# Transformer block: gated convolution, dilated attention and gated feed-forward, split-precision matmuls

A Trainium2 kernel in Tile, and a series of changes to it. Each change is traced through the code, then its result is given.

The kernel runs a 1024-token block whose matrix products work on F32R high and low parts; many of them go through `winograd`, which works on quarter blocks of the weights. TensorE carries the main stream of products, and `tick` advances background generators and timed steps for splits, loads and stores. Attention walks 12 pairs of group and head pair, eight blocks each, in steps: `att_s` forms scores and a row minimum, `att_e` the exponentials and their sums, `att_t` the transposes and `att_p` the products with the values. Large SBUF tiles come from tag "b" with `NSLOT` slots, while tags "d" and "c" hold staging tiles and half tiles; values, and the statistics and outputs of groups 0 and 1, pass through DRAM tiles. Tile derives the semaphores from the accesses in code order and gives each tile its slot at its first write.

## The inputs

The reference program's inputs, by name, type and shape:

~~~text
x: float32 [1, 1024, 1024]
rel_bias_table: float32 [32, 24]
g_pre_mix: float32 [1, 1024]
w_in: float32 [1, 1024, 8704]
b_glu: float32 [1, 2048]
w_dw: float32 [1, 31, 1024]
b_dw: float32 [1, 1024]
g_conv_ln: float32 [1, 1024]
b_conv_ln: float32 [1, 1024]
w_conv_out: float32 [1, 1024, 1024]
b_conv_out: float32 [1, 1024]
w_attn_out: float32 [1, 512, 1024]
w_mix_out: float32 [1, 1024, 1024]
g_post_mix: float32 [1, 1024]
g_pre_ffn: float32 [1, 1024]
w_ffn_in: float32 [1, 1024, 5632]
w_ffn_out: float32 [1, 2816, 1024]
g_post_ffn: float32 [1, 1024]
~~~

## The kernel

This version passes the check below. Parts that the changes do not touch are left out, as marked.

~~~python
from contextlib import ExitStack
from collections import deque
import math
import concourse.bass as bass
import concourse.tile as tile
from concourse import mybir
from concourse._compat import with_exitstack
F32 = mybir.dt.float32
F32R = mybir.dt.float32r
AF = mybir.ActivationFunctionType
OP = mybir.AluOpType
AX = mybir.AxisListType
T = 1024
D = 1024
KT = 8
H = 512
FF = 2816
FT = FF // 128
TAPS = 31
DILS = (1, 4, 8)
SPAN = 128
NEG = -1e30
RMS_EPS = 1e-6
ROOT = 1 / 32
LN_EPS = 1e-5
RV, RU = 0.42, 0.8
LD, PC = 2, (18, 20, 26)
FIRST = 4
LATE = 1
EARLY = 1
PLAIN = 2
LAST = 5
NSLOT = 42
NRING = 3
NHALF = 11
C_PRE, C_BU, C_BG, C_DW, C_BDW = 0, 8, 16, 24, 24 + 8 * TAPS
C_GLN = C_BDW + 8
C_BLN, C_BCO, C_POST, C_PREF, C_POSTF = (C_GLN + 8 * (i + 1) for i in range(5))
NPAR = C_POSTF + 8
def f(ap):
    return ap.bitcast(F32)
class Build:
    def __init__(self, ctx, tc, aps):
        self.tc, self.nc = tc, tc.nc
        self.__dict__.update(aps)
        self.small = ctx.enter_context(tc.tile_pool(name="small", bufs=1))
        self.pool = ctx.enter_context(tc.tile_pool(name="big", bufs=1))
        self.pctx = None
        self.dram = ctx.enter_context(tc.tile_pool(name="dr", bufs=1, space=bass.MemoryType.DRAM))
        ctx.enter_context(tc.manual_schedule())
        self.uid = 0
        self.gens = []
        self.raw, self.hl, self.pieces, self.plan = {}, {}, deque(), {}
        self.jobs, self.sent, self.queued = [], 0, 0
        self.wsplit = self.nc.vector
    def slot(self, dt=F32, shape=None):
        self.uid += 1
        return self.pool.tile(shape or [128, 1024], dt, tag="b", bufs=NSLOT, name=f"b{self.uid}")
    def ring(self):
        self.uid += 1
        return self.pool.tile([128, 1024], F32, tag="d", bufs=NRING, name=f"d{self.uid}")
    def half(self, dt=F32):
        self.uid += 1
        return self.pool.tile([128, 512], dt, tag="c", bufs=NHALF, name=f"c{self.uid}")
    def banks(self, **tags):
        if self.pctx:
            self.pctx.close()
        self.pctx = ExitStack()
        self.uid += 1
        self.psum = self.pctx.enter_context(self.tc.tile_pool(
            name=f"ps{self.uid}", bufs=1, space=bass.MemoryType.PSUM, reuse_waits="tile"))
        self.tags = tags
    def bank(self, tag="g"):
        self.uid += 1
        return self.psum.tile([128, 512], F32, tag=tag, bufs=self.tags[tag], name=f"p{self.uid}")
    def tiny(self, n, tag, bufs):
        self.uid += 1
        return self.small.tile([128, n], F32, tag=tag, bufs=bufs, name=f"{tag}{self.uid}")
    def bg(self, g):
        e = [g, 0]
        self.gens.append(e)
        return e
    ticks, conv_sums = 0, False
    def later(self, n, step):
        self.plan.setdefault(self.ticks + n, []).append(step)
    def tick(self):
        self.ticks += 1
        for step in self.plan.pop(self.ticks, ()):
            step()
        if self.ticks % self.PIECE == 0 and self.pieces:
            self.one_piece()
        for e in list(self.gens):
            if e[1] > 0:
                e[1] -= 1
                continue
            try:
                e[1] = next(e[0]) or 0
            except StopIteration:
                self.gens.remove(e)
# ... lines 100 to 109 left out
    def first_sums(self, e):
        while self.T is None:
            next(e[0])
        self.sums = e
    def finish(self, e):
        if e in self.gens:
            for _ in e[0]:
                pass
            self.gens.remove(e)
    PIECE = 3
    def one_piece(self):
        self.pieces.popleft()[1]()
    def flush(self, i):
        while any(p[0] <= i for p in self.pieces):
            self.one_piece()
    def load_ahead(self, i):
        while self.sent < min(len(self.jobs), i + 1):
            j = self.sent
            src, n, kind = self.jobs[j]
            self.raw[j] = self.ring() if kind == "row1" else self.slot()
            self.nc.sync.dma_start(self.raw[j][:, :n], src)
            self.sent += 1
    def part(self, i, c):
        nc = self.nc
        n = self.jobs[i][1]
        s = slice(c * n // 2, (c + 1) * n // 2)
        if c == 0:
            self.hl[i] = (self.slot(F32R), self.slot(F32R))
        hi, lo = self.hl[i]
        r = self.raw[i]
        nc.scalar.copy(hi[:, s], r[:, s])
        (nc.vector if c == 0 else self.wsplit).tensor_tensor(lo[:, s], r[:, s], f(hi[:, s]), op=OP.subtract)
        if c == 1:
            del self.raw[i]
    def both(self, x):
        hi, lo = self.slot(F32R), self.slot(F32R)
        self.nc.scalar.copy(hi, x)
        self.wsplit.tensor_tensor(lo, x, f(hi), op=OP.subtract)
        return hi, lo
    def quarters(self, i, c):
        nc = self.nc
        if c == 0:
            self.hl[i] = {}
        o = self.hl[i]
        r1, r2 = self.raw[i - 1], self.raw[i]
        a11, a12, a21, a22 = r1[:, :H], r1[:, H:], r2[:, :H], r2[:, H:]
        add = self.wsplit.tensor_tensor
        l, r = slice(0, H), slice(H, 2 * H)
        if c == 0:
            h, w = self.both(r1)
            o["A11"], o["A12"] = (h[:, l], w[:, l]), (h[:, r], w[:, r])
        elif c == 1:
            self.s12 = self.ring()
            add(self.s12[:, l], a21, a22, op=OP.add)
            add(self.s12[:, r], self.s12[:, l], a11, op=OP.add)
        elif c == 2:
            h, w = self.both(self.s12)
            o["S1"], o["S2"] = (h[:, l], w[:, l]), (h[:, r], w[:, r])
        elif c == 3:
            self.s34 = self.slot()
            add(self.s34[:, l], a11, a21, op=OP.add)
            add(self.s34[:, r], self.s12[:, r], a12, op=OP.add)
            self.s12 = None
        elif c == 4:
            h, w = self.both(self.s34)
            o["S3"], o["S4"] = (h[:, l], w[:, l]), (h[:, r], w[:, r])
            self.s34 = None
        else:
            x = self.slot(F32R)
            nc.scalar.copy(x[:, l], a22)
            add(x[:, r], a22, f(x[:, l]), op=OP.subtract)
            o["A22"] = (x[:, l], x[:, r])
            del self.raw[i], self.raw[i - 1], self.hl[i]
    def queue_split(self, i):
        while self.queued < min(self.sent, i + 1):
            j = self.queued
            if self.jobs[j][2] == "row2":
                for c in range(3):
                    self.pieces.append((j, lambda j=j, c=c: self.quarters(j, c)))
            elif self.jobs[j][2] != "row1":
                for c in range(2):
                    self.pieces.append((j, lambda j=j, c=c: self.part(j, c)))
            self.queued += 1
    ahead = 0
    def weights(self, i):
        J = self.jobs
        def after(j):
            j += 1
            while j + 1 < len(J) and J[j + 1][2] in ("second", "row2"):
                j += 1
            return j
        j = after(i - 1) if i == 0 or J[i][2] not in ("second", "row2") else i
        j = after(j)
        j += self.ahead
        self.load_ahead(after(j))
        self.queue_split(j)
        self.flush(i)
        return self.hl.pop(i)
    def timed(self, now, then, load, split):
        self.load_ahead(now[-1])
        self.queue_split(now[-1])
        self.flush(now[-1])
        self.plan.setdefault(self.ticks + load, []).append(lambda: self.load_ahead(then[-1]))
        self.plan.setdefault(self.ticks + split, []).append(lambda: self.queue_split(then[-1]))
        return [self.hl.pop(i) for i in now]
    def pair(self, i):
        J = self.jobs
        self.load_ahead(i)
        self.queue_split(i)
        self.flush(i)
        n, t = i + 1, self.ticks
        todo = [(1, lambda: self.quarters(i, 3)), (8, lambda: self.quarters(i, 4)), (10, lambda: self.quarters(i, 5))]
        if n < len(J) and J[n][2] == "row1":
            todo += [(LD, lambda: self.load_ahead(n + 1))]
            todo += [(k, lambda c=c: self.quarters(n + 1, c)) for c, k in enumerate(PC)]
            if self.conv_sums:
                todo.append((22, self.channel_sum))
            self.queued = n + 2
        elif n < len(J):
            todo += [(3, lambda: self.load_ahead(n + 1)), (16, lambda: self.queue_split(n + 1))]
        for k, s in todo:
            self.plan.setdefault(t + k, []).append(s)
        return self.hl[i]
# ... lines 233 to 257 left out
    def winograd(self, W, T, f11, f12, f21, f22):
        nc = self.nc
        X, Z = self.bank(), self.bank()
# ... lines 261 to 265 left out
        Z = x1 = None
        self.prod(X, W["S2"], T["T2"], False, False)
        nc.scalar.copy(x2, X)
        V = self.bank()
# ... lines 270 to 284 left out
        V = x2 = None
# ... lines 286 to 289 left out
    def quarter_sums(self, B, blocks):
        nc = self.nc
        T = {n: [] for n in ("T1", "T2", "T3", "T4")}
        T["B11"], T["B21"], T["B22"] = blocks
        def keep(name, x):
            x = self.split(x, H)
            T[name].append((x[:, :H], x[:, H:]))
# ... lines 297 to 315 left out
    def rstd(self, acc, n, eps_col, gap=3):
# ... lines 317 to 325 left out
        nc.vector.reciprocal(rs[:, :nt], st[:, :nt])
        nc.vector.tensor_tensor(st[:, :nt], rs[:, :nt], rs[:, :nt], op=OP.mult)
        nc.vector.scalar_tensor_tensor(st[:, :nt], ps[:, :nt], eps_col, st[:, :nt], op0=OP.add, op1=OP.mult)
        nc.vector.tensor_scalar(st[:, :nt], st[:, :nt], -0.5, 1.5, op0=OP.mult, op1=OP.add)
        nc.vector.tensor_tensor(rs[:, :nt], rs[:, :nt], st[:, :nt], op=OP.mult)
        yield gap
        out = []
# ... lines 333 to 335 left out
                nc.tensor.transpose(pb[:, (t - b) * 128:(t - b + 1) * 128],
                                    rs[:, t:t + 1].to_broadcast([128, 128]), self.ident)
            out.append(pb)
        return out
    def consts(self):
        nc = self.nc
        self.ident = self.small.tile([128, 128], F32, name="ident")
        nc.gpsimd.dma_start(self.ident, self.p_ident)
        tab = self.small.tile([33, 24], F32, name="tab")
        nc.gpsimd.memset(tab[32:33, :], 1.0)
        nc.gpsimd.dma_start(tab[0:32, :], self.p_tab)
        self.tab = tab
        self.mean_col = self.small.tile([128, 1], F32, name="mean_col")
        nc.vector.memset(self.mean_col, 1.0 / D)
        self.eps_rms = self.small.tile([128, 1], F32, name="eps_rms")
        nc.vector.memset(self.eps_rms, RMS_EPS)
        self.eps_ln = self.small.tile([128, 1], F32, name="eps_ln")
        nc.vector.memset(self.eps_ln, LN_EPS)
        warm = self.tiny(1, "warm", 1)
        nc.scalar.activation(warm, self.eps_ln, AF.Square)
    def col(self, c):
        return self.par[:, c:c + 1]
    def bias_lines(self):
        nc = self.nc
        self.rep = []
        def load(g):
            oh = self.slot()
            nc.sync.dma_start(oh[0:33, :384], self.p_onehot[g])
            return oh
        nxt = load(0)
        yield 10
        for g in range(3):
# ... lines 368 to 373 left out
            line = self.dram.tile([8, 384], F32, name=f"line{g}")
            nc.sync.dma_start(line, oh[64:72, :384])
            rep = self.dram.tile([8, 128, 384], F32, name=f"rep{g}")
# ... lines 377 to 390 left out
    def start(self, jobs):
        nc = self.nc
        n = len(jobs)
        xs = [self.slot() for _ in range(KT)]
        for i in jobs:
            self.raw[i] = self.slot()
        self.sent = self.queued = jobs[-1] + 1
        self.gains = self.small.tile([128, 8], F32, name="gains")
        nc.scalar.dma_start(self.gains, self.p_par[:, C_PRE:C_PRE + 8])
        w = [(self.raw[i], self.jobs[i][0]) for i in jobs]
        nc.sync.dma_start(w[0][0][:, :256], w[0][1][:, :256])
        nc.sync.dma_start(xs[0][:, :H], self.xT[0][:, :H])
        nc.scalar.dma_start(xs[0][:, H:], self.xT[0][:, H:])
        self.consts()
        for x, d in w[1:]:
            nc.sync.dma_start(x[:, :256], d[:, :256])
        nc.sync.dma_start(xs[1], self.xT[1])
        for x, d in w:
            nc.sync.dma_start(x[:, 256:], d[:, 256:])
        w = x = None
        for kt in range(2, KT):
            nc.sync.dma_start(xs[kt], self.xT[kt])
        self.par = self.small.tile([128, NPAR], F32, name="par")
        nc.gpsimd.dma_start(self.par, self.p_par)
        banks = [[self.bank() for _ in range(2)] for _ in range(n)]
        W = [(self.slot(F32R), self.slot(F32R)) for _ in range(n)]
        self.hH, self.hL, acc = [], [], None
        def weight_parts(i, kt):
            s = slice(kt * 128, (kt + 2) * 128)
            wh, wl = W[i]
            nc.scalar.copy(wh[:, s], self.raw[jobs[i]][:, s])
            nc.vector.tensor_tensor(wl[:, s], self.raw[jobs[i]][:, s], f(wh[:, s]), op=OP.subtract)
# ... lines 423 to 486 left out
    def h_rhs(self, hf):
        s = slice(hf * H, (hf + 1) * H)
        return lambda kt: (self.hH[kt][:, s], self.hL[kt][:, s])
    def gate_out(self, j, sg, hf, ps, raw):
        nc = self.nc
        s = sg[:, hf * H:(hf + 1) * H]
# ... lines 493 to 495 left out
        nc.scalar.activation(s, ps, AF.Sigmoid, bias=self.col(C_BG + j))
    def glu_out(self, j, sg, hf, ps, raw):
        nc = self.nc
        s = sg[:, hf * H:(hf + 1) * H]
# ... lines 500 to 503 left out
        nc.vector.scalar_tensor_tensor(s, ps, self.col(C_BU + j), s, op0=OP.add, op1=OP.mult)
    def gate(self, j, job, raw=False):
        w = self.weights(job)
        sg = self.slot()
        for hf in range(2):
            self.gate_out(j, sg, hf, self.unit(w, self.h_rhs(hf), KT), raw)
        return sg
    def glu(self, j, job, sg, raw=False):
        w = self.weights(job)
        for hf in range(2):
            self.glu_out(j, sg, hf, self.unit(w, self.h_rhs(hf), KT), raw)
        return sg
    def lag(self, b, i):
        return self.col(C_DW + b * TAPS + i)
    def conv_consts(self):
        nc = self.nc
        self.nbu = self.small.tile([128, 8], F32, name="nbu")
        nc.vector.tensor_scalar(self.nbu, self.par[:, C_BU:C_BU + 8], -1.0, None, op0=OP.mult)
        w = self.par[:, C_DW:C_DW + 8 * TAPS].rearrange("p (b i) -> p b i", b=8)
        self.pairs = self.small.tile([128, 8, 15], F32, name="pairs")
        nc.vector.tensor_tensor(self.pairs, w[:, :, 0:30:2], w[:, :, 1:31:2], op=OP.add)
        self.bias2 = self.small.tile([128, 8], F32, name="bias2")
        nc.vector.tensor_scalar(self.bias2, self.par[:, C_BDW:C_BDW + 8], 2.0, None, op0=OP.mult)
    def conv(self):
# ... lines 528 to 530 left out
        def fetch(b):
            u = self.slot()
            nc.sync.dma_start(u, self.d_u[b])
            return u
# ... lines 535 to 541 left out
        for b in range(8):
# ... lines 543 to 549 left out
            A = [self.bank("cv") for _ in range(3)]
# ... lines 551 to 577 left out
            A = s = None
# ... lines 579 to 584 left out
            yield 1
    def channel_sum(self):
        if self.to_sum:
            self.nc.gpsimd.tensor_tensor(self.csum, self.csum, self.to_sum.popleft(), op=OP.add)
    @property
    def conv_gap(self):
        self.cg = (self.cg + 1) % len(self.CONV)
        return self.CONV[self.cg]
    cg, CONV = 0, (0, 1, 0, 0, 0, 1)
    def half_out(self, dst, hf, x):
        self.nc.sync.dma_start(dst[:, hf * H:(hf + 1) * H], x)
    HOLD = 5
    def hold(self, step):
        self.later(self.HOLD, step)
    def glu_pair(self, j, job):
        nc = self.nc
        s = [None, None]
        def sigmoid(x):
            nc.scalar.activation(x, x, AF.Sigmoid, bias=self.col(C_BG + j))
        def f11(z, x):
            nc.vector.tensor_tensor(x, z, x, op=OP.add)
            s[0] = x
            return lambda: sigmoid(x)
        def f22(x, v):
            nc.vector.scalar_tensor_tensor(v, x, self.nbu[:, j:j + 1], v, op0=OP.add, op1=OP.add)
            s[1] = v
# ... lines 611 to 624 left out
        self.winograd(self.pair(job), self.T, f11, f12, f21, f22)
    def gate_pair(self, dst, job):
        nc = self.nc
        def row1(hf):
            def g(z, x):
                nc.vector.tensor_tensor(x, z, x, op=OP.add)
                def rest():
                    nc.scalar.activation(x, x, AF.Sigmoid)
                    self.hold(lambda: self.half_out(dst[0], hf, x))
                return rest
            return g
        def f22(x, v):
            nc.vector.tensor_tensor(v, x, v, op=OP.add)
            def rest():
                nc.scalar.activation(v, v, AF.Sigmoid, scale=-1.0)
                self.hold(lambda: self.half_out(dst[1], 1, v))
            return rest
        def f21(x):
            o = self.half()
            nc.scalar.activation(o, x, AF.Sigmoid, scale=-1.0)
            self.hold(lambda: self.half_out(dst[1], 0, o))
        self.winograd(self.pair(job), self.T, row1(0), row1(1), f21, f22)
    def qk_pair(self, g, hp, job):
# ... lines 648 to 650 left out
        def perm(t):
            return t if dil == 1 else t.rearrange("p (c m) -> p m c", c=dil)
        def nat(t):
            return t if dil == 1 else t.rearrange("p (m c) -> p m c", c=dil)
        def out(dst, part, hf, t):
            d = dst[part * 128:part * 128 + 128]
            if dil == 1:
                self.half_out(d, hf, t)
            else:
                nc.sync.dma_start(d.rearrange("p (c h m) -> p c h m", c=dil, h=2)[:, :, hf],
                                  t.rearrange("p (c m) -> p c m", c=dil))
        def parts(y, hf, dst, scale):
            h = self.half(F32R)
            if scale is None:
# ... lines 665 to 669 left out
            def store():
                out(dst, 0, hf, f(h))
                out(dst, 1, hf, y)
            self.hold(store)
        def row1(hf):
            def g(z, x):
                y = self.half()
                nc.vector.tensor_tensor(perm(y), nat(z), nat(x), op=OP.add)
                return lambda: parts(y, hf, dk, None)
            return g
        def f22(x, v):
            y = self.half()
            nc.vector.tensor_tensor(perm(y), nat(x), nat(v), op=OP.add)
            return lambda: parts(y, 1, dq, 0.125)
# ... lines 684 to 687 left out
            def store():
                out(dq, 0, 0, f(h))
                out(dq, 1, 0, f(l))
            self.hold(store)
        self.winograd(self.pair(job), self.T, row1(0), row1(1), f21, f22)
    def stacks(self, g, hp):
        st = self.tiny(96, "stat", 3).rearrange("p (g u e) -> p g u e", g=3, u=8)
        return [g, hp, [[None] * 3, [None] * 3], None, st]
    def stack_load(self, p, i):
        nc = self.nc
        dk, dq = self.d_qk[p[0], p[1]]
        top, low = slice(0, 64), slice(64, 128)
        if i < 2:
            a, b = self.slot(F32R), self.slot(F32R)
            nc.sync.dma_start(f(a[top]), dq[i * 64:i * 64 + 64])
            nc.sync.dma_start(f(b[low]), dq[128 + i * 64:192 + i * 64])
            p[2][i][1:] = a, b
        elif i < 4:
            k = self.slot(F32R)
            for part, rows in enumerate((top, low)):
                e = part * 128 + (i - 2) * 64
                nc.sync.dma_start(f(k[rows]), dk[e:e + 64])
            p[2][i - 2][0] = k
        else:
            p[3] = self.bias_tile(p[0], p[1])
    def double(self, p, hf):
        s, top, low = slice(hf * H, (hf + 1) * H), slice(0, 64), slice(64, 128)
        for k, a, b in p[2]:
            self.nc.gpsimd.tensor_copy(a[low, s], f(a[top, s]))
            self.nc.gpsimd.tensor_copy(b[top, s], f(b[low, s]))
    def other_stats(self, p):
        for i in range(2):
            self.nc.sync.dma_start(p[4][:, i], self.d_st[i, p[1]].rearrange("(p u) e -> p u e", u=8))
    def others(self, hp):
        outs = [self.slot(), self.slot()]
        for i, o in enumerate(outs):
            self.nc.sync.dma_start(o.rearrange("p (u e) -> p u e", u=8),
                                   self.d_att[i, hp].rearrange("(p u) e -> p u e", u=8))
        return outs
    def values(self, g, hp):
        x = self.slot()
        src = self.d_v[g, hp]
        if g == 0:
            self.nc.sync.dma_start(x, src)
        elif g == 1:
            self.nc.sync.dma_start(x.rearrange("p (b f) -> p b f", b=2),
                                   src.rearrange("(b p c) e -> p b (c e)", b=2, c=4))
        else:
            self.nc.sync.dma_start(x, src.rearrange("(p u) e -> p (u e)", u=8))
        return x
    @staticmethod
    def place(g, u):
        return u % 2 * 4 + u // 2 if g == 1 else u
    def value_parts(self, x, i):
        v = self.slot(F32R)
        d = v.rearrange("p (t e c) -> p t e c", t=8, e=2)
        y = x[:, i * H:(i + 1) * H].rearrange("p (t c) -> p t c", t=8)
        self.nc.scalar.copy(d[:, :, 0], y)
        self.nc.gpsimd.tensor_tensor(d[:, :, 1], y, f(d[:, :, 0]), op=OP.subtract)
        return v
    def v(self, g, hg, now, then):
        nc = self.nc
        W = self.timed(now, then, 4, 16)
        def out(i, x):
            for e in range(2):
                if g == 0:
                    nc.sync.dma_start(self.d_v[g, 2 * hg + e][:, (i - 2) * 128:(i + 2) * 128], x[:, e * H:(e + 1) * H])
                    continue
                nc.sync.dma_start(self.d_v[g, 2 * hg + e].rearrange("(t p) c -> p t c", p=128)[:, i - 2:i + 2],
                                  x.rearrange("p (t e c) -> p t e c", t=4, e=2)[:, :, e])
            self.vn += i == 6
        for i in range(0, 8, 2):
            ps = self.bank()
            for e in range(2):
                t = slice((i + e) * 128, (i + e + 1) * 128)
                o = ps[:, e * 256:(e + 1) * 256]
                for kt in range(KT):
                    hi, lo = W[kt // 4]
                    s = slice((kt % 4) * 256, (kt % 4 + 1) * 256)
                    a, b = self.hH[kt][:, t], self.hL[kt][:, t]
                    nc.tensor.matmul(o, a, hi[:, s], start=kt == 0, stop=False)
                    self.beat()
                    nc.tensor.matmul(o, a, lo[:, s], start=False, stop=False)
                    self.beat()
                    nc.tensor.matmul(o, b, hi[:, s], start=False, stop=kt == KT - 1)
                    self.beat()
                    if kt % 2:
                        self.tick()
            if i % 4 == 0:
                x = self.ring()
            if g == 0:
                nc.scalar.copy(x.rearrange("p (e t c) -> p t e c", e=2, t=4)[:, i % 4:i % 4 + 2],
                               ps.rearrange("p (t e c) -> p t e c", t=2, e=2))
            else:
                nc.scalar.copy(x[:, (i % 4) * 256:(i % 4) * 256 + H], ps)
            if i % 4:
                self.later(2, lambda i=i, x=x: out(i, x))
                x = None
    LT, LP = 3, 4
    normed, loaded = False, False
    def attention(self):
        live, s, total = {}, 0, 96
        order = [(g, 2 * hg + i) for hg in range(2) for g in range(3) for i in range(2)]
        nxt, cur, u, x, V = self.stacks(*order.pop(0)), None, 8, None, None
        for i in range(5):
            self.stack_load(nxt, i)
        def there():
            return nxt[1] // 2 * 3 + nxt[0] < self.vn
        while s < total + self.LP:
            if s < total:
                if x is None and nxt and there():
                    x = self.values(*nxt[:2])
                if u == 8:
                    while not self.normed or x is None:
                        if x is None and there():
                            x, wait = self.values(*nxt[:2]), 45
                        elif x is not None and cur is None and not V:
                            wait -= 1
                            if wait < 0:
                                V = [self.value_parts(x, i) for i in range(2)]
                        yield 0
                    if cur is None:
                        self.double(nxt, 0)
                        self.double(nxt, 1)
                    else:
                        V = []
                    cur, u, nxt = nxt, 0, None
                live[s] = a = {}
                self.att_s(a, cur, V, u)
                u += 1
                if u in (3, 4):
                    if len(V) < 2:
                        V.append(self.value_parts(x, u - 3))
                    if u == 4:
                        x = None
                if u == 6 and cur[0] == 2:
                    self.other_stats(cur)
                if u in (6, 7) and nxt:
                    self.double(nxt, u - 6)
                if u == 8:
                    cur[2] = cur[3] = V = None
                if u == 1 and order:
                    nxt = self.stacks(*order.pop(0))
                for i in range(u - 1, u) if s >= 8 else range(2 * u - 2, 2 * u):
                    if i < 5 and nxt:
                        self.stack_load(nxt, i)
            if 0 <= s - 1 < total:
                self.att_e(live[s - 1])
            yield 0
            if 0 <= s - self.LT < total:
                self.att_t(live[s - self.LT])
                yield 0
# ... lines 840 to 842 left out
    def att_s(self, a, p, V, u):
        nc = self.nc
        g, hp, ops, bt, st = p
        if g == 0:
            blocks = [u - 1, u] if u else [u]
        elif g == 1:
            blocks = [u - 1, u] if u % 2 else [u]
        else:
            blocks = [u]
        n = 128 * len(blocks)
        q, k = slice(u * 128, (u + 1) * 128), slice(blocks[0] * 128, blocks[0] * 128 + n)
        ps = self.bank("s")
        for hh in range(2):
            y, *x = ops[hh]
            for i in range(2):
                nc.tensor.matmul(ps[:, hh * 256:hh * 256 + n], x[i][:, q], y[:, k], start=i == 0, stop=i == 1)
        sp = self.half()
        for hh in range(2):
            nc.vector.tensor_tensor_reduce(sp[:, hh * 256:hh * 256 + n], ps[:, hh * 256:hh * 256 + n],
                                           bt[:, hh * 256 + 256 - n:(hh + 1) * 256], 1.0, 3e38, OP.add, OP.min,
                                           st[:, g, self.place(g, u), hh:hh + 1])
        a.update(g=g, hp=hp, u=u, blocks=blocks, sp=sp, V=V, p=p, n=n)
    def att_e(self, a):
        nc = self.nc
        sp, n, g, u = a["sp"], a["n"], a["g"], a["u"]
        st = a["p"][4][:, g, self.place(g, u)]
        for hh in range(2):
            nc.scalar.activation(sp[:, hh * 256:hh * 256 + n], sp[:, hh * 256:hh * 256 + n], AF.Exp, scale=-1.0,
                                 bias=st[:, hh:hh + 1], accum_out=st[:, 2 + hh:3 + hh])
        if u == 7 and g < 2:
            self.tokens_out(g, self.d_st[g, a["hp"]], a["p"][4][:, g])
    def tokens_out(self, g, dst, src):
        if g == 0:
            d = dst.rearrange("(u p) e -> p u e", p=128)
            self.nc.sync.dma_start(d, src)
        else:
            self.nc.sync.dma_start(dst.rearrange("(b p c) e -> p b (c e)", b=2, c=4),
                                   src.rearrange("p (b c) e -> p b (c e)", b=2))
    def att_t(self, a):
        nc = self.nc
        nb = len(a["blocks"])
        ps = self.bank("t")
        for hh in range(2):
            for kb in range(nb):
                i = hh * nb + kb
                nc.tensor.transpose(ps[:, i * 128:(i + 1) * 128],
                                    a["sp"][:, hh * 256 + kb * 128:hh * 256 + (kb + 1) * 128], self.ident)
        a["sp"] = None
        n = 2 * nb * 128
        hi, lo = self.half(F32R), self.half(F32R)
        nc.scalar.copy(hi[:, :n], ps[:, :n])
        nc.vector.tensor_tensor(lo[:, :n], ps[:, :n], f(hi[:, :n]), op=OP.subtract)
        a["pt"] = hi, lo
    def att_p(self, a):
        nc = self.nc
        g, hp, u, nb = a["g"], a["hp"], a["u"], len(a["blocks"])
        ps = self.bank("o")
        hi, lo = a["pt"]
        for hh in range(2):
            o = hh * 128
            for i, kb in enumerate(a["blocks"]):
                kb = self.place(g, kb)
                c = (kb % 4) * 256 + hh * 128
                v = a["V"][kb // 4]
                s = slice((hh * nb + i) * 128, (hh * nb + i + 1) * 128)
                nc.tensor.matmul(ps[:, o:o + 128], hi[:, s], v[:, c:c + 128], start=i == 0, stop=False,
                                 skip_group_check=True)
                nc.tensor.matmul(ps[:, o:o + 64], lo[:, s], v[:, c:c + 64], start=False, stop=i == nb - 1,
                                 skip_group_check=True)
            yield 0
        if u == 0:
            self.O = self.ring() if g < 2 else self.slot()
        w = self.place(g, u)
        nc.vector.tensor_reduce(self.O[:, w * 128:(w + 1) * 128].rearrange("p (h c) -> p h c", h=2),
                                ps[:, :256].rearrange("p (h e c) -> p h c e", h=2, e=2), AX.X, OP.add)
        if u == 7:
            if g < 2:
                self.tokens_out(g, self.d_att[g, hp], self.O.rearrange("p (u e) -> p u e", u=8))
            else:
                self.merges.append(self.bg(self.merge(hp, a["p"][4], self.O)))
            self.O = None
    def merge(self, hp, st, last):
        nc = self.nc
        late = 1 + (hp > 1)
        while hp > 1 and (self.fine is not None or hp > len(self.OT) + 2):
            yield 0
        O = [*self.others(hp), last]
# ... lines 930 to 975 left out
    def out_parts(self):
        for hp in range(2):
# ... lines 978 to 981 left out
            x = None
    def split(self, src, n):
        nc = self.nc
        s = self.slot(F32R)
        nc.scalar.copy(s[:, :n], src)
        nc.vector.tensor_tensor(s[:, 512:512 + n], src, f(s[:, :n]), op=OP.subtract)
        return s
    def rhs(self, ops):
        return lambda kt: (ops[kt][:, :512], ops[kt][:, 512:])
    def conv_norm(self):
# ... lines 992 to 995 left out
        A = []
        def load():
            A.append(self.slot())
            nc.sync.dma_start(A[-1], self.d_conv[len(A) - 1])
# ... lines 1000 to 1042 left out
    def conv_split(self):
        self.cop = [[], []]
        nc = self.nc
        def load(i):
            hf, b = divmod(i, 8)
            x = self.half()
            nc.sync.dma_start(x, self.d_act[b][:, hf * H:(hf + 1) * H])
            return x
        x = [load(i) for i in range(3)]
        yield 14
        for i in range(16):
            self.cop[i // 8].append(self.split(x.pop(0), H))
            if i < 13:
                x.append(load(i + 3))
            yield 3 if i < 5 else 1
            while i == 5 and self.hH is not None:
                yield 0
    def rstd_rows(self, m, e):
        nc = self.nc
        v = self.tiny(4, "rr", 4)
        a, r, t = v[:, 0:1], v[:, 1:2], v[:, 2:3]
        nc.scalar.activation(t, m, AF.Sqrt, bias=e)
        nc.vector.tensor_tensor(a, m, e, op=OP.add)
        nc.vector.reciprocal(r, t)
        nc.vector.scalar_tensor_tensor(t, r, r, a, op0=OP.mult, op1=OP.mult)
        nc.vector.tensor_scalar(t, t, -0.5, 1.5, op0=OP.mult, op1=OP.add)
        nc.vector.tensor_tensor(r, r, t, op=OP.mult)
        return r
    def residual(self, banks, x, gain, out, gap=0):
        nc = self.nc
        ss = self.tiny(4, "ss", 4)
        for nh in range(2):
            nc.scalar.activation(out[:, nh * H:(nh + 1) * H], banks[nh], AF.Square, scale=ROOT, accum_out=ss[:, nh:nh + 1])
        yield gap
        nc.vector.tensor_scalar(ss[:, 2:3], ss[:, 0:1], RMS_EPS, None, op0=OP.add)
        r = self.rstd_rows(ss[:, 1:2], ss[:, 2:3])
        yield gap
        for nh in range(2):
            s = slice(nh * H, (nh + 1) * H)
            nc.vector.scalar_tensor_tensor(out[:, s], banks[nh], r, gain[:, s], op0=OP.mult, op1=OP.mult)
            yield gap
        for nh in range(2):
            s = slice(nh * H, (nh + 1) * H)
            nc.vector.tensor_tensor(out[:, s], out[:, s], x[nh], op=OP.add)
            yield gap
    def mix_norm(self, tt, banks, x):
        nc = self.nc
        x2 = self.ring()
        yield from self.residual(banks, x, self.g_mix, x2)
        nc.sync.dma_start(self.d_x2[tt], x2)
        yield 1
        hn = self.slot()
        ss = self.tiny(4, "ss", 4)
        nc.scalar.activation(hn, x2, AF.Square, scale=ROOT, accum_out=ss[:, 0:1])
        r = self.rstd_rows(ss[:, 0:1], self.eps_rms)
        nc.scalar.activation(hn, x2, AF.Copy, scale=r)
        self.hn[tt // 4].append(hn)
        if tt % 4 == 3:
            yield 8
            op, y = [], None
            for kt in range(8):
                ps = self.bank("s")
                for i in range(4):
                    nc.tensor.transpose(ps[:, i * 128:(i + 1) * 128], self.hn[tt // 4][i][:, kt * 128:(kt + 1) * 128], self.ident)
                if y is not None:
                    op.append(self.split(y, H))
                if kt % 2 == 0:
                    x = self.slot()
                y = x[:, (kt % 2) * H:(kt % 2 + 1) * H]
                nc.scalar.activation(y, ps, AF.Copy, scale=self.col(C_PREF + kt))
                self.h2f[tt // 4].append(y)
                yield 1
            op.append(self.split(y, H))
            self.h2[tt // 4] = op
            self.hn[tt // 4] = None
    def row_gain(self, src):
        g = self.slot()
        self.nc.sync.dma_start(g, bass.AP(tensor=src.tensor, offset=src.offset, ap=[[0, 128], [1, D]]))
        return g
def build(ctx, tc, aps):
    B = Build(ctx, tc, aps)
    nc = B.nc
    J = B.jobs
    w_in = aps["w_in"]
    def job(src, n=1024, kind=""):
        J.append((src, n, kind))
        return len(J) - 1
    NQ, NK = 0, 12
    NU, NG, NGA, NGC = 24, 32, 40, 48
    def pair(a, b):
        job(w_in[a], kind="row1")
        return job(w_in[b], kind="row2")
# ... lines 1135 to 1145 left out
    mx = [job(aps["w_mx"][j]) for j in range(8)]
    fi = [(job(aps["w_fi"][j], kind="row1" if j >= PLAIN else ""),
           job(aps["w_fi"][FT + j], kind="row2" if j >= PLAIN else "")) for j in range(FT)]
    B.d_conv = [B.dram.tile([128, 1024], F32, name=f"dconv{b}") for b in range(8)]
    B.d_ga = [B.dram.tile([128, 1024], F32, name=f"dga{b}") for b in range(8)]
    B.d_act = [B.dram.tile([128, 1024], F32, name=f"dact{b}") for b in range(8)]
    B.d_u = [B.dram.tile([128, 1024], F32, name=f"du{b}") for b in range(8)]
    B.d_qk = {(g, hp): [B.dram.tile([256, 1024], F32, name=f"d{n}{g}{hp}") for n in "kq"]
              for g in range(3) for hp in range(4)}
    B.d_gc = [B.dram.tile([128, 1024], F32, name=f"dgc{b}") for b in range(8)]
    B.d_x2 = [B.dram.tile([128, 1024], F32, name=f"dx2{t}") for t in range(8)]
    B.d_q = {n: [B.dram.tile([128, H], F32, name=f"dq{n}_{p}") for p in range(FT // 2)]
             for n in ("A11", "A12", "A22", "S1", "S2", "S3", "S4")}
    B.d_att = {(g, hp): B.dram.tile([T, 128], F32, name=f"datt{g}{hp}") for g in range(2) for hp in range(4)}
    B.d_v = {(g, hp): B.dram.tile([T, 128] if g else [128, T], F32, name=f"dv{g}{hp}") for g in range(3) for hp in range(4)}
    B.d_ot = [B.dram.tile([128, 1024], F32, name=f"dot{p}") for p in range(2)]
    B.d_st = {(g, hp): B.dram.tile([T, 4], F32, name=f"dst{g}{hp}") for g in range(2) for hp in range(4)}
    def u_out(j, x):
        nc.sync.dma_start(B.d_u[j], x)
        B.un = j + 1
    B.vn, B.un = 0, 0
# ... lines 1167 to 1212 left out
    def beside():
        B.wsplit = nc.gpsimd
        B.conv_sums = True
        B.bg(conv)
# ... lines 1217 to 1261 left out
    def gate_load(d):
        c = B.slot()
        nc.sync.dma_start(c, d)
        return c
# ... lines 1266 to 1316 left out
    W = [B.weights(mx[0])]
# ... lines 1318 to 1320 left out
    def load_x(tt):
        x = (B.half(), B.half())
        for nh in range(2):
            nc.sync.dma_start(x[nh], aps["x"][tt * 128:(tt + 1) * 128, nh * H:(nh + 1) * H])
        return x
    B.PIECE = 2
    xt = {0: load_x(0), 1: load_x(1)}
    for tiles in ((0, 1), (2,), (3,), (4,), (5,), (6,), (7,)):
        banks = {tt: (B.bank(), B.bank()) for tt in tiles}
        for kt in range(KT):
            if len(W) == kt:
                B.ahead = int(kt < KT - 1)
                W.append(B.weights(mx[kt]))
            for tt in tiles:
                m = mop[tt // 4]
                o = (tt % 4) * 128
                for st, wt, a, b in ((m[kt][:, o:o + 128], W[kt][0], 1, 0), (m[kt][:, o:o + 128], W[kt][1], 0, 0),
                                     (m[kt][:, H + o:H + o + 128], W[kt][0], 0, 1)):
                    for nh in range(2):
                        nc.tensor.matmul(banks[tt][nh], st, wt[:, nh * H:(nh + 1) * H], start=bool(kt == 0 and a),
                                         stop=bool(kt == KT - 1 and b))
                B.tick()
                B.tick()
            if tiles[0] == 7:
                W[kt] = None
        B.PIECE = 3
        B.ahead = 0
        m = None
        for tt in tiles:
# ... lines 1350 to 1360 left out
    def spill(p, name, x):
        nc.sync.dma_start(B.d_q[name][p], x)
# ... lines 1363 to 1415 left out
    NP = FT // 2
    ORDER = (("A11", "B11"), ("A12", "B21"), ("S2", "T2"), ("S1", "T1"), ("S4", "B22"), ("S3", "T3"), ("A22", "T4"))
    wo = aps["w_fo"]
    Wo, al, ws, T2, T3 = {}, {}, {}, {}, {}
    L, R = slice(0, H), slice(H, T)
    def w_load(p, r, c):
        if (p, r) not in Wo:
            Wo[p, r] = B.slot()
        s = (L, R)[c]
        nc.sync.dma_start(Wo[p, r][:, s], wo[2 * p + r][:, s])
    def a_load(k):
        if k < 7 * NP:
            x = B.half()
            nc.sync.dma_start(x, B.d_q[ORDER[k // NP][0]][k % NP])
            al[k] = x
# ... lines 1431 to 1437 left out
    def t2(p):
        if p // 2 not in T2:
            T2[p // 2] = B.slot()
        return T2[p // 2][:, (L, R)[p % 2]]
# ... lines 1442 to 1466 left out
    LEAD, AHEAD = 5, 3
    def first():
        yield 14
        for k in range(AHEAD):
            splits(k)
            yield 3
# ... lines 1473 to 1475 left out
        def f11(z, x):
            nc.vector.tensor_tensor(x, z, x, op=OP.add)
            s[0] = x
            return lambda: nc.scalar.activation(x, x, AF.Silu)
        def f22(x, v):
            nc.vector.tensor_tensor(v, x, v, op=OP.add)
            s[1] = v
# ... lines 1483 to 1511 left out
    C = [[B.slot() for _ in range(4)], []]
    SS = [[B.tiny(4, "so", 8) for _ in range(4)] for _ in range(2)]
    def square(h, t, c, src):
        q = B.half()
        nc.scalar.activation(q, src, AF.Square, scale=ROOT, accum_out=SS[h][t][:, c:c + 1])
# ... lines 1517 to 1532 left out
    def x2_load(i):
        X2[i] = B.slot()
        nc.sync.dma_start(X2[i], B.d_x2[i])
    def snap(dst, banks):
        for t in range(4):
            nc.scalar.copy(dst[t], banks[t])
# ... lines 1539 to 1560 left out
    X, Y = [B.bank("x") for _ in range(4)], None
    for i in range(7):
        if i == 1 or i == 3:
            Y = [B.bank("y") for _ in range(4)]
# ... lines 1565 to 1620 left out
def kernel(**inputs):
# ... lines 1622 to 1625 left out
    A = np.ascontiguousarray
    def tiles(w, k):
        n = w.shape[1] // 128
        return A(w.reshape(k, 128, n, 128).transpose(2, 1, 0, 3).reshape(n, 128, k * 128))
# ... lines 1630 to 1632 left out
    def pc(v):
        return v.reshape(-1, 128).T
# ... lines 1635 to 1667 left out
    aps = {n: nc.dram_tensor(n, a.shape, mybir.dt.from_np(a.dtype), kind="ExternalInput").ap()
           for n, a in arrays.items()}
    aps["out"] = nc.dram_tensor("out", (1024, 1024), F32, kind="ExternalOutput").ap()
# ... lines 1671 to 1675 left out
~~~

## The check

Each version is built for the chip and then run in the instruction-level simulator with its race detector on. The run must end, and the outputs must be finite and agree with the reference within bounds. A version can fail by a data race (a PSUM bank conflict among them), a semaphore race, a deadlock, NaN or inf, wrong values, a read of memory that it has not written, or a refusal by the build. The simulator fills memory that was never written with NaN and refuses most reads of bytes that still belong to an earlier tile. Tile gives a tile its slot at its first write; tiles of one tag take their slots in the order in which the code first writes them, while other ready work may be reordered; a deadlock over slots is found when the kernel is built.

## Change 1, to the kernel above

~~~diff
--- before.py
+++ after.py
@@ -876,8 +876,9 @@
             d = dst.rearrange("(u p) e -> p u e", p=128)
             self.nc.sync.dma_start(d, src)
         else:
-            self.nc.sync.dma_start(dst.rearrange("(b p c) e -> p b (c e)", b=2, c=4),
-                                   src.rearrange("p (b c) e -> p b (c e)", b=2))
+            d = dst.rearrange("(b p c) e -> b p c e", b=2, c=4)
+            for b in range(2):
+                self.nc.sync.dma_start(d[b], src[:, b::2, :])
     def att_t(self, a):
         nc = self.nc
         nb = len(a["blocks"])
@@ -901,7 +902,6 @@
         for hh in range(2):
             o = hh * 128
             for i, kb in enumerate(a["blocks"]):
-                kb = self.place(g, kb)
                 c = (kb % 4) * 256 + hh * 128
                 v = a["V"][kb // 4]
                 s = slice((hh * nb + i) * 128, (hh * nb + i + 1) * 128)
~~~

For group 1, the change makes `tokens_out` send two DMAs that read `src[:, b::2, :]`, and it drops the `place` mapping of `kb` in `att_p`. Two things are to be checked: whether `src[:, b::2, :]` selects the positions at which `self.O` and `st` hold parity `b`, and whether block `kb` of the tile loaded by `values` lies at index `kb` of `V`.

`att_p` still reduces into `self.O` at `w = self.place(g, u)`, and `att_s` still writes `st[:, g, self.place(g, u), hh:hh + 1]`. For group 1 `place` returns `u % 2 * 4 + u // 2`, so positions 0 to 7 hold blocks 0, 2, 4, 6, 1, 3, 5, 7. `src[:, 0::2, :]` takes positions 0, 2, 4, 6, which are blocks 0, 4, 1, 5, while `d[0]` needs 0, 2, 4, 6. `src[:, 1::2, :]` takes blocks 2, 6, 3, 7, while `d[1]` needs 1, 3, 5, 7. Only blocks 0 and 7 reach their own tokens.

`values` still loads group 1 with `"(b p c) e -> p b (c e)"`, so block `kb` lies at index `place(1, kb)`: block 1 at 4, block 2 at 1. With `kb` unmapped, query block 1 multiplies its weights for block 1 by the values at index 1, which are block 2's. Six of the eight indices are wrong.

This second fault acts first, since `att_p` fills `self.O` before `tokens_out` sends it. Every position is written, so nothing is NaN; `d_att` and `d_st` for group 1 simply carry finite, wrong rows.

Verdict: it gives wrong values.

Result: the version gave wrong values.

~~~text
output 0 (1, 1024, 1024): relative error 1.264e-01 (under 2e-2 is asked for); farthest at (0, 2, 836): -0.4425273537635803 for 3.332752227783203
~~~

## Change 2, to the kernel above

~~~diff
--- before.py
+++ after.py
@@ -865,12 +865,12 @@
     def att_e(self, a):
         nc = self.nc
         sp, n, g, u = a["sp"], a["n"], a["g"], a["u"]
-        st = a["p"][4][:, g, self.place(g, u)]
+        st = a["p"][4]
         for hh in range(2):
             nc.scalar.activation(sp[:, hh * 256:hh * 256 + n], sp[:, hh * 256:hh * 256 + n], AF.Exp, scale=-1.0,
-                                 bias=st[:, hh:hh + 1], accum_out=st[:, 2 + hh:3 + hh])
+                                 bias=st[:, g, u, hh:hh + 1], accum_out=st[:, g, u, 2 + hh:3 + hh])
         if u == 7 and g < 2:
-            self.tokens_out(g, self.d_st[g, a["hp"]], a["p"][4][:, g])
+            self.tokens_out(g, self.d_st[g, a["hp"]], st[:, g])
     def tokens_out(self, g, dst, src):
         if g == 0:
             d = dst.rearrange("(u p) e -> p u e", p=128)
~~~

The change makes `att_e` index the statistics tile by `u` directly, for both the bias and the accumulated sum, instead of through `place`. Two things are to be checked: whether `st[:, g, u, hh:hh + 1]` is the entry that `att_s` wrote for the same `u` before `att_e` reads it, and whether the sums lie in the order in which `tokens_out` sends `st[:, g]`.

`att_s` still writes the row minimum to `st[:, g, self.place(g, u), hh:hh + 1]`. For group 1, blocks 0, 1, 2, 3, 4 write entries 0, 4, 1, 5, 2. In `attention` each step calls `att_s` for its own block and then `att_e(live[s - 1])`, so `att_e` for block 2 comes right after `att_s` for block 3.

At that moment entries 0, 4, 1 and 5 have minima. `att_e` for block 1 has already read entry 1, which holds block 2's minimum: written, but wrong. `att_e` for block 2 takes `bias=st[:, g, u, hh:hh + 1]` from entry 2, whose writer is `att_s` for block 4, later in the code and ordered behind this read. `stacks` makes a new `stat` tile for each pair and `other_stats` loads only when `cur[0] == 2`, so nothing has filled entry 2. The activation reads bytes with no writer.

The sums are a second fault: they lie in natural order, while `tokens_out` sends position `b * 4 + c`. That is reached only at `u == 7`, after the bad read at `u == 2`.

Verdict: it reads memory that it has not written, or goes out of bounds.

Result: the version read memory that it had not written, or went out of bounds.

~~~text
RuntimeError: Attempt to read data for sbuf tensor stat823_5747 (id: 682) accessed memory that's uninitialized
~~~

## Change 3, to the kernel above

~~~diff
--- before.py
+++ after.py
@@ -800,18 +800,12 @@
                 if u == 8:
                     while not self.normed or x is None:
                         if x is None and there():
-                            x, wait = self.values(*nxt[:2]), 45
-                        elif x is not None and cur is None and not V:
-                            wait -= 1
-                            if wait < 0:
-                                V = [self.value_parts(x, i) for i in range(2)]
+                            x = self.values(*nxt[:2])
                         yield 0
                     if cur is None:
                         self.double(nxt, 0)
                         self.double(nxt, 1)
-                    else:
-                        V = []
-                    cur, u, nxt = nxt, 0, None
+                    V, cur, u, nxt = [], nxt, 0, None
                 live[s] = a = {}
                 self.att_s(a, cur, V, u)
                 u += 1
~~~

The change removes the countdown that built the first `V` early in `attention`, so each `V` starts empty and is filled after the third and fourth blocks. Two things are to be checked: whether both `value_parts` tiles are in the list held by `live` before `att_p` indexes `a["V"]`, and whether their later first writes still obtain slots of tag "b" without a circular wait.

`att_s` stores the list itself with `a.update(... V=V ...)`, so later appends are visible through `live`. `value_parts` runs when `u` has become 3 and 4, that is, in the steps of blocks 2 and 3. Block 0's `att_t` runs at `s - self.LT`, with `LT` 3, so it falls in block 3's step, below the second append. `att_p` unpacks `a["pt"]`, which only `att_t` sets, so it follows both appends. At `u == 8`, `V = None` rebinds the name and leaves the lists in `live` whole.

The countdown did not steer the waiting loop: `while not self.normed or x is None` and its `yield 0` are untouched, so every other step falls on the same beat. `x` stays bound from `self.values` to `x = None` at `u == 4`, as in the kernel above, and both `value_parts` calls read it before that. The two `V` tiles now begin later and end with the same `att_p` calls. At the second `value_parts` call of the first pair `x` is in use beside both `V` tiles, one tag "b" tile more than at that point in the kernel above, but every later pair there already builds its `V` in this way, so 42 slots likely suffice, and each first write then waits only on accesses that come earlier in the code.

Verdict: it passes the check.

Result: the version passed the check.

## Change 4, to the kernel above

~~~diff
--- before.py
+++ after.py
@@ -726,18 +726,16 @@
         return outs
     def values(self, g, hp):
         x = self.slot()
+        d = x.rearrange("p (u e) -> p u e", u=8)
         src = self.d_v[g, hp]
         if g == 0:
-            self.nc.sync.dma_start(x, src)
+            self.nc.sync.dma_start(d, src.rearrange("(u p) e -> p u e", p=128))
         elif g == 1:
-            self.nc.sync.dma_start(x.rearrange("p (b f) -> p b f", b=2),
-                                   src.rearrange("(b p c) e -> p b (c e)", b=2, c=4))
+            for b in range(2):
+                self.nc.sync.dma_start(d[:, b::2, :], src.rearrange("(b p c) e -> b p c e", b=2, c=4)[b])
         else:
-            self.nc.sync.dma_start(x, src.rearrange("(p u) e -> p (u e)", u=8))
+            self.nc.sync.dma_start(d, src.rearrange("(p u) e -> p u e", u=8))
         return x
-    @staticmethod
-    def place(g, u):
-        return u % 2 * 4 + u // 2 if g == 1 else u
     def value_parts(self, x, i):
         v = self.slot(F32R)
         d = v.rearrange("p (t e c) -> p t e c", t=8, e=2)
@@ -750,9 +748,6 @@
         W = self.timed(now, then, 4, 16)
         def out(i, x):
             for e in range(2):
-                if g == 0:
-                    nc.sync.dma_start(self.d_v[g, 2 * hg + e][:, (i - 2) * 128:(i + 2) * 128], x[:, e * H:(e + 1) * H])
-                    continue
                 nc.sync.dma_start(self.d_v[g, 2 * hg + e].rearrange("(t p) c -> p t c", p=128)[:, i - 2:i + 2],
                                   x.rearrange("p (t e c) -> p t e c", t=4, e=2)[:, :, e])
             self.vn += i == 6
@@ -775,12 +770,9 @@
                         self.tick()
             if i % 4 == 0:
                 x = self.ring()
-            if g == 0:
-                nc.scalar.copy(x.rearrange("p (e t c) -> p t e c", e=2, t=4)[:, i % 4:i % 4 + 2],
-                               ps.rearrange("p (t e c) -> p t e c", t=2, e=2))
+                nc.scalar.copy(x[:, :H], ps)
             else:
-                nc.scalar.copy(x[:, (i % 4) * 256:(i % 4) * 256 + H], ps)
-            if i % 4:
+                nc.scalar.copy(x[:, H:], ps)
                 self.later(2, lambda i=i, x=x: out(i, x))
                 x = None
     LT, LP = 3, 4
@@ -860,24 +852,25 @@
         for hh in range(2):
             nc.vector.tensor_tensor_reduce(sp[:, hh * 256:hh * 256 + n], ps[:, hh * 256:hh * 256 + n],
                                            bt[:, hh * 256 + 256 - n:(hh + 1) * 256], 1.0, 3e38, OP.add, OP.min,
-                                           st[:, g, self.place(g, u), hh:hh + 1])
+                                           st[:, g, u, hh:hh + 1])
         a.update(g=g, hp=hp, u=u, blocks=blocks, sp=sp, V=V, p=p, n=n)
     def att_e(self, a):
         nc = self.nc
         sp, n, g, u = a["sp"], a["n"], a["g"], a["u"]
-        st = a["p"][4][:, g, self.place(g, u)]
+        st = a["p"][4]
         for hh in range(2):
             nc.scalar.activation(sp[:, hh * 256:hh * 256 + n], sp[:, hh * 256:hh * 256 + n], AF.Exp, scale=-1.0,
-                                 bias=st[:, hh:hh + 1], accum_out=st[:, 2 + hh:3 + hh])
+                                 bias=st[:, g, u, hh:hh + 1], accum_out=st[:, g, u, 2 + hh:3 + hh])
         if u == 7 and g < 2:
-            self.tokens_out(g, self.d_st[g, a["hp"]], a["p"][4][:, g])
+            self.tokens_out(g, self.d_st[g, a["hp"]], st[:, g])
     def tokens_out(self, g, dst, src):
         if g == 0:
             d = dst.rearrange("(u p) e -> p u e", p=128)
             self.nc.sync.dma_start(d, src)
         else:
-            self.nc.sync.dma_start(dst.rearrange("(b p c) e -> p b (c e)", b=2, c=4),
-                                   src.rearrange("p (b c) e -> p b (c e)", b=2))
+            d = dst.rearrange("(b p c) e -> b p c e", b=2, c=4)
+            for b in range(2):
+                self.nc.sync.dma_start(d[b], src[:, b::2, :])
     def att_t(self, a):
         nc = self.nc
         nb = len(a["blocks"])
@@ -901,7 +894,6 @@
         for hh in range(2):
             o = hh * 128
             for i, kb in enumerate(a["blocks"]):
-                kb = self.place(g, kb)
                 c = (kb % 4) * 256 + hh * 128
                 v = a["V"][kb // 4]
                 s = slice((hh * nb + i) * 128, (hh * nb + i + 1) * 128)
@@ -912,8 +904,7 @@
             yield 0
         if u == 0:
             self.O = self.ring() if g < 2 else self.slot()
-        w = self.place(g, u)
-        nc.vector.tensor_reduce(self.O[:, w * 128:(w + 1) * 128].rearrange("p (h c) -> p h c", h=2),
+        nc.vector.tensor_reduce(self.O[:, u * 128:(u + 1) * 128].rearrange("p (h c) -> p h c", h=2),
                                 ps[:, :256].rearrange("p (h e c) -> p h c e", h=2, e=2), AX.X, OP.add)
         if u == 7:
             if g < 2:
@@ -1157,7 +1148,7 @@
     B.d_q = {n: [B.dram.tile([128, H], F32, name=f"dq{n}_{p}") for p in range(FT // 2)]
              for n in ("A11", "A12", "A22", "S1", "S2", "S3", "S4")}
     B.d_att = {(g, hp): B.dram.tile([T, 128], F32, name=f"datt{g}{hp}") for g in range(2) for hp in range(4)}
-    B.d_v = {(g, hp): B.dram.tile([T, 128] if g else [128, T], F32, name=f"dv{g}{hp}") for g in range(3) for hp in range(4)}
+    B.d_v = {(g, hp): B.dram.tile([T, 128], F32, name=f"dv{g}{hp}") for g in range(3) for hp in range(4)}
     B.d_ot = [B.dram.tile([128, 1024], F32, name=f"dot{p}") for p in range(2)]
     B.d_st = {(g, hp): B.dram.tile([T, 4], F32, name=f"dst{g}{hp}") for g in range(2) for hp in range(4)}
     def u_out(j, x):
~~~

The change removes `place` and keeps values, statistics and outputs in natural block order, with `d_v` in one shape for all groups and the DMAs rewritten to match. Two things are to be checked: whether the strided DMAs in `values` and `tokens_out` map group 1's tokens to the blocks that attention uses, and whether group 0's `d_v` is written and read in one layout.

`qk_pair` stores at `"p (c h m) -> p c h m"`, so with dilation 4 column block `2c + b` holds tokens `b * 512 + p * 4 + c`. `values` now reads `"(b p c) e -> b p c e"` at `[b]` into `d[:, b::2, :]`, where index `c` of the slice is position `b + 2c`: the same block. The two DMAs fill positions 0, 2, 4, 6 and 1, 3, 5, 7, all eight. `value_parts` keeps that order, and `att_p` uses `kb` directly. `att_s`, `att_e` and the reduction into `self.O` all index by `u`, and `tokens_out` sends `src[:, b::2, :]` to `d[b]`, the inverse of the load.

For group 0, `x` in `v` holds four token blocks as `(t e c)`, since each `ps` has 256 columns per block. `out` writes them to rows `t * 128 + p` of a `[T, 128]` tile, blocks 0 to 3 at `i == 2` and 4 to 7 at `i == 6`. `values` reads `"(u p) e -> p u e"`, the same rows. No `slot` or `ring` call is added or moved.

Verdict: it passes the check.

Result: the version passed the check.
